# A change to a kernel

A Trainium2 kernel in raw Bass. Each change is traced through the code before it is run; then its result is given, and at the end why.

## The inputs

From the reference program:

~~~python
D_MODEL = 2048
BATCH = 1
SEQ = 256
DEPTH = 2
DEC_BATCH = 8
DEC_SEQ = 1
PAST_LEN = 1024
PAGE_SIZE = 128
CONV_CH = 1024
CONV_WIDTH = 31
CONV_STATE = CONV_WIDTH - 1
MLA_HEADS = 8
QK_NOPE = 128
QK_ROPE = 64
V_DIM = 128
MLA_WIDTH = MLA_HEADS * V_DIM
Q_LORA = 512
KV_LORA = 256
MLA_SCALE = (QK_NOPE + QK_ROPE) ** -0.5
ROPE_BASE = 10000.0
Q_BLOCK = 128
MIX_WIDTH = CONV_CH + MLA_WIDTH
IN_SPLITS = (CONV_CH, CONV_CH, CONV_CH, Q_LORA, KV_LORA, QK_ROPE, MLA_WIDTH)
IN_COLS = 3 * CONV_CH + Q_LORA + KV_LORA + QK_ROPE + MLA_WIDTH
N_MEM = 256
MEM_HEADS = 4
MEM_HEAD_DIM = 128
MEM_WIDTH = MEM_HEADS * MEM_HEAD_DIM
MEM_SCALE = MEM_HEAD_DIM ** -0.5
EPS = 1e-6
kernel_name = "hymba_conformer_mla_memxattn_step"
~~~

The reference program's inputs, by name, type and shape:

~~~text
x_prompt: float32 [1, 256, 2048]
x_sample: float32 [8, 1, 2048]
mem_prompt: float32 [1, 256, 2048]
cache_kv_latent: float32 [80, 2, 128, 256]
cache_k_rope: float32 [80, 2, 128, 64]
state_conv: float32 [8, 2, 30, 1024]
cache_mem_k: float32 [8, 2, 256, 4, 128]
cache_mem_v: float32 [8, 2, 256, 4, 128]
page_table: int32 [8, 8]
norm_mix_pre: float32 [2, 2048]
w_in: float32 [2, 2048, 4928]
conv_w: float32 [2, 31, 1024]
conv_b: float32 [2, 1024]
conv_ln_g: float32 [2, 1024]
conv_ln_b: float32 [2, 1024]
q_norm_g: float32 [2, 512]
w_uq: float32 [2, 512, 8, 192]
kv_norm_g: float32 [2, 256]
w_uk: float32 [2, 256, 8, 128]
w_uv: float32 [2, 256, 8, 128]
w_out: float32 [2, 2048, 2048]
norm_mix_post: float32 [2, 2048]
norm_x_pre: float32 [2, 2048]
norm_mem: float32 [2, 2048]
w_xq: float32 [2, 2048, 4, 128]
w_mk: float32 [2, 2048, 4, 128]
w_mv: float32 [2, 2048, 4, 128]
w_xo: float32 [2, 4, 128, 2048]
norm_x_post: float32 [2, 2048]
~~~

## The kernel

This version passes the check below. Parts that the changes do not touch are left out, as marked.

~~~python
import numpy as np
import concourse.bass as bass
from concourse import mybir
F32 = mybir.dt.float32
F32R = mybir.dt.float32r
I32 = mybir.dt.int32
ALU = mybir.AluOpType
ACT = mybir.ActivationFunctionType
AX = mybir.AxisListType.X
ds = bass.ds
P = 128
D = 2048
KC = D // P
TP = 256
NB = 8
T = TP + NB
L = 2
PAGE, NPAGE = 128, 8
NPHYS = 80
CONV_CH, CW = 1024, 31
CS = CW - 1
CC = CONV_CH // P
H, DN, DR, DV = 8, 128, 64, 128
QL, KVL = 512, 256
SCALE = float((DN + DR) ** -0.5)
NM, MH, MD = 256, 4, 128
# ... lines 27 to 34 left out
G_MIX, G_POST, G_XPRE, G_MEM, G_XPOST, C_B, LN_G, LN_B, G_Q, G_KV = 0, 16, 32, 48, 64, 80, 88, 96, 104, 108
NPAR = 110
NU = 72
NG = 84
U_KPE, U_HEAD, U_MK, U_OUT, U_MV, U_XQ, U_XO = 6, 8, 40, 44, 60, 64, 68
NST = 2
# ... lines 41 to 43 left out
        self.sem, self.n, self.first = nc.alloc_semaphore(name), n, first
    def at(self, l, k):
        return l * self.n + (k + self.first)
class Chain:
    def __init__(self, nc, eng, name, n):
        self.eng, self.sem, self.n, self.k, self.l, self.off = eng, nc.alloc_semaphore(name), n, 0, 0, 0
    def step(self, ins):
        ins.then_inc(self.sem, 1)
        self.k += 1
        return self.k
    def wait(self, k=None):
        self.eng.wait_ge(self.sem, self.l * self.n + (self.off + (self.k if k is None else k)))
NP = NB // 2
PR = 32 + NB
QUADS, NCH = NB // 4, 8
PP = 2
KEYS = PP * PAGE
def build(nc, A, O):
    def sb(name, shape, dt=F32):
        return nc.alloc_sbuf_tensor(name, shape, dt)
    xT = sb("xT", [P, KC, T])
    whi = sb("whi", [P, 2, D], F32R)
    wlo = sb("wlo", [P, 2, D], F32R)
    stage = sb("stage", [P, NST, D])
    ident = sb("ident", [P, P])
    ones = sb("ones", [P, P])
    epsv = sb("epsv", [P, 1])
    cosT = sb("cosT", [P, T])
# ... lines 72 to 81 left out
    rowq = sb("rowq", [P, 8])
    rowr = sb("rowr", [P, 8])
    kvT = sb("kvT", [P, 2, T])
    kpeT = sb("kpeT", [P, T])
# ... lines 86 to 92 stand in the diff
    uext = sb("uext", [P, CS + T])
    sm = sb("sm", [P, 16])
    smD = sb("smD", [P, 2, 8])
    ABYTES = KC * T * 4
    BASE = (nc.sbuf_base + 31) // 32 * 32
    def at(name, shape, off, dt=F32):
        n = int(np.prod(shape[1:])) * 4
        assert BASE + off + n <= nc.sbuf_usable_end, (name, BASE + off + n - nc.sbuf_usable_end)
        return nc.alloc_sbuf_tensor_at(name, shape, dt, offset=BASE + off)
    A0, A1, B0, B1, W = 0, ABYTES, 2 * ABYTES, 3 * ABYTES, 4 * ABYTES
    M = W + 42016
    HALF = ABYTES // 2
    Ahi = at("Ahi", [P, KC, T], A0, F32R)
    Alo = at("Alo", [P, KC, T], A1, F32R)
    Bhi = at("Bhi", [P, KC, T], B0, F32R)
    Blo = at("Blo", [P, KC, T], B1, F32R)
# ... lines 109 to 117 left out
    convY = at("convY", [P, CC, T], B0)
# ... lines 119 to 122 left out
    convctx = at("convctx", [P, CC, NB, CS], W)
# ... lines 124 to 135 left out
    qpr = at("qpr", [P, T], W + 29728)
    qsw = at("qsw", [P, T], W + 30784)
    kvS = at("kvS", [P, 512], W + 31840)
    sS = at("sS", [P, 384], W + 33888)
    pTS = at("pTS", [P, 384], W + 35424)
# ... lines 141 to 160 stand in the diff
    ssq = at("ssq", [P, T], W + 21056)
    mvN = at("mvN", [P, 2, MH, MD], W + 29440)
    mvT = at("mvT", [P, 2, NM], W + 33536)
    mkN = at("mkN", [P, 2, 2, MD], W + 35584)
# ... lines 165 to 181 left out
    U = [bank("U0"), bank("U1")]
    ST = bank("ST")
    HAB = nc.alloc_psum_tensor("HAB", [P, 1024], F32)
    HA, HB = HAB[:, 0:512], HAB[:, 512:1024]
    HC, HD, HE = (bank(n) for n in ("HC", "HD", "HE"))
    allbanks = [U[0], U[1], ST, HA, HB, HC, HD, HE]
    def S(name):
        return nc.alloc_semaphore(name)
    credited = []
    def C(name, n, first=1, natural=False):
        c = Count(nc, name, n, first)
        if not natural:
            credited.append(c)
        return c
    stage_full = [S(f"stage_full{s}") for s in range(NST)]
    split_hi = C("split_hi", NU, NST)
    split_lo = C("split_lo", NU, NST)
    unit_done = C("unit_done", NU, 2)
    u_evac = C("u_evac", NG, 2)
# ... lines 201 to 208 left out
    stat = C("stat", 8, 0, natural=True)
    std = C("std", 7, 0, natural=True)
    rsq = C("rsq", 7, -1, natural=True)
# ... lines 212 to 216 left out
    ctx_load, wuvD_load, wu_load = S("ctx_load"), S("wuvD_load"), S("wu_load")
    ctx_mm, ctx_ev = C("ctx_mm", 4), C("ctx_ev", 4)
    kvt_mm, kvt_ev = C("kvt_mm", 2), C("kvt_ev", 2)
    wkT_mm, wkT_ev, qp_mm, qp_ev, rope_rdy = C("wkT_mm", H), C("wkT_ev", H), C("qp_mm", 4), C("qp_ev", 4), C("rope_rdy", 4)
    qn_mm, qn_ev, kv_mm, kv_ev = C("qn_mm", H), C("qn_ev", H), C("kv_mm", H), C("kv_ev", H)
    sc_mm, ql_mm, ql_ev, m_rdy, ex_rdy, p_rdy = (C(n, H) for n in ("sc_mm", "ql_mm", "ql_ev", "m_rdy", "ex_rdy", "p_rdy"))
# ... lines 223 to 234 stand in the diff
    z_rdy = C("z_rdy", 1)
    ln_act, ln_f, ln_hi, ln_lo = C("ln_act", CC), C("ln_f", CC), C("ln_hi", CC), C("ln_lo", CC)
    ssq_zero, ssq_add = C("ssq_zero", 2), C("ssq_add", 32)
    mn_hi, mn_lo = C("mn_hi", KC), C("mn_lo", KC)
    mn_mm = C("mn_mm", 8)
    mt_mm, mt_ev = C("mt_mm", 8), C("mt_ev", 8)
# ... lines 241 to 244 left out
        C(n, MH) for n in ("xs_mm", "xm_rdy", "xex", "xp_rdy", "xT_mm", "xT_ev", "xv_mm", "xv_ev"))
    kT_mm, kT_act, kT_dve, ys_mm = (C(n, NB) for n in ("kT_mm", "kT_act", "kT_dve", "ys_mm"))
    qm_rdy, ym_rdy, yex, yp_rdy, ypT_mm, ypT_ev, yo_mm, yo_ev, yoT_mm, yoT_ev = (
        C(n, 1) for n in ("qm_rdy", "ym_rdy", "yex", "yp_rdy", "ypT_mm", "ypT_ev", "yo_mm", "yo_ev", "yoT_mm", "yoT_ev"))
    xo_hi, xo_lo = C("xo_hi", 1), C("xo_lo", 1)
    fin_mm, fin_act, fin_dve = S("fin_mm"), S("fin_act"), S("fin_dve")
    st_lat, st_conv, st_y, st_shift = S("st_lat"), S("st_conv"), S("st_y"), S("st_shift")
    st_mk = [S("st_mk0"), S("st_mk1")]
    passed = S("passed")
    def wait_apart(eng, sem, value):
        eng.wait_ge(sem, value)
        eng.sem_inc(passed, 1)
    def bc(ap, shape):
        return ap.to_broadcast(shape)
# ... lines 259 to 266 left out
    w_uv = A["w_uv"].rearrange("l (k p) h e -> p (l k) (h e)", p=P)
# ... lines 268 to 277 left out
    convp_d = O["convp"].rearrange("a l s c -> s (a l) c")
    convs_d = O["convs"].rearrange("b l s c -> b (l s) c")
# ... lines 280 to 286 stand in the diff
        if n == 0:
# ... lines 288 to 295 stand in the diff
            eng.dma_start(cp[e][:, pp, j, :], lat_d[:, ds(page * L + l, 1), :].rearrange("t a r -> t (a r)")
                          ).then_inc(cp_load[hf][e], 16)
    def kt_wait(eng, l, n, k):
        if n and k in (1, 3):
            eng.wait_ge(kt_dve.sem, kt_dve.at(l, 2 * (n - 1) + (k + 1) // 2))
        else:
            eng.wait_ge(kt_act.sem, kt_act.at(l, 3 * n + 3 + k // 2 if n else k + 1))
# ... lines 303 to 307 left out
    def _(sp):
# ... lines 309 to 322 left out
        for l in range(L):
# ... lines 324 to 331 left out
            for j in range(2):
                dst = stage[:, j, 0:8 * DR].rearrange("p (k n) -> p k n", n=DR)
# ... lines 334 to 339 left out
            def load_out(j):
                load(l, U_OUT + j, j % NST, block_of(j % NST), w_out[:, ds(l * KC, KC), j * P:(j + 1) * P])
            load_mk(0)
            load_mk(1)
            load_pages(sp, l, 0, 0)
            load_mk(2)
# ... lines 346 to 359 stand in the diff
                    load(l, U_OUT + 4 + j + i * 4, j % NST, block_of(j % NST),
                         w_out[:, ds(l * KC, KC), ds(i * 512 + (512 + j * P), P)])
            for j in range(4):
                load(l, U_MV + j, j % NST, block_of(j % NST), w_mv[:, ds(l * KC, KC), P * j:P * (j + 1)])
# ... lines 364 to 368 left out
        sp.wait_ge(fin_act, 8)
        sp.wait_ge(fin_dve, 8)
        sp.dma_start(O["yp"].rearrange("a (t p) d -> p (a t) d", p=P), yN[:, :, :]).then_inc(st_y, 16)
# ... lines 372 to 375 left out
    def _(pool):
# ... lines 377 to 392 left out
        for l in range(L):
# ... lines 394 to 402 left out
            def load_up(i, done):
# ... lines 404 to 411 left out
                pool.dma_start(wuv[:, :, :, :].rearrange("p k a b -> p k (a b)"),
                               w_uv[:, ds(l * 2, 2), ds(i * 2 * DV, 2 * DV)]).then_inc(wu_load, 16)
            pool.wait_ge(stat.sem, stat.at(l, 1))
# ... lines 415 to 418 left out
            pool.dma_start(lats_d[:, ds(l, 1), :].rearrange("b a r -> b (a r)"), cnew[:, :]).then_inc(st_lat, 16)
            pool.dma_start(kpes_d[:, ds(l, 1), :].rearrange("b a r -> b (a r)"), kpn[:, :]).then_inc(st_lat, 16)
# ... lines 421 to 436 stand in the diff
                    pool.wait_ge(mfd_lo.sem, mfd_lo.at(l, 1))
                    pool.wait_ge(ln_lo.sem, ln_lo.at(l, CC))
                    wait_apart(pool, st_conv, l * 32 + 32)
# ... lines 440 to 442 left out
                with pool.Fori(0, 8) as i:
                    for e in range(2):
                        if e == 0:
                            pool.wait_ge(ssq_zero.sem, ssq_zero.at(l, half + 1))
                        pool.wait_ge(ssq_add.sem, ssq_add.at(l, i * 2 + (e + 16 * half)))
                        pool.wait_ge(u_evac.sem, u_evac.at(l, i * 2 + (k0 + e + 1)))
# ... lines 449 to 483 left out
    def _(pe):
        mm, tr = nc.tensor.matmul, nc.tensor.transpose
# ... lines 486 to 524 left out
        for l in range(L):
            def unit(u, n, hi, lo, ready=None, kc=KC, k0=0, start=True, stop=True, wide=False):
                s = n % 2
                bk = U[n % 2]
                pe.wait_ge(split_lo.sem, split_lo.at(l, u + 1))
                if start:
                    pe.wait_ge(u_evac.sem, u_evac.at(l, u - 1))
                cols = hi.shape[2]
                for k in range(kc):
                    if ready is not None and k % 4 == 0:
                        ready(k // 4)
                    w = slice(k * P, (k + 1) * P)
                    a = (start and k == 0)
                    z = (stop and k == kc - 1)
                    mm(bk[:, 0:cols], whi[:, s, w], hi[:, k0 + k, :], start=a, stop=False)
# ... lines 540 to 545 stand in the diff
                    waits(k)
                    last = mm(ST[:, 0:T], ones[:, :], x, start=(k == 0), stop=(k == len(tiles) - 1))
                last.then_inc(stat.sem, 1)
            if l:
                sums(1, [yg[:, c, :] for c in range(KC)], 0, lambda k: pe.wait_ge(sq_rdy.sem, sq_rdy.at(l, k // 4 + 1)))
            Ah, Al = Ahi[:, :, :], Alo[:, :, :]
            unit(0, 0, Ah, Al, ready=lambda q: pe.wait_ge(h_lo.sem, h_lo.at(l, q + 1)))
# ... lines 553 to 556 left out
            sums(2, [sqq[:, c, :] for c in range(4)], 1, lambda k: pe.wait_ge(u_evac.sem, u_evac.at(l, k + 1)))
# ... lines 558 to 569 left out
            for q in range(4):
                bk = (HA, HB, HC, HD)[q]
# ... lines 572 to 593 left out
            with pe.Fori(0, 4) as i:
                for e in range(2):
# ... lines 596 to 640 left out
                    for t in range(3):
                        last = tr(HE[:, t * P:(t + 1) * P], sS[:, t * P:(t + 1) * P], ident[:, :])
                    last.then_inc(pT_mm.sem, 1)
                    unit(u + 3, 3, Ah, Al)
                    pe.wait_ge(pT_ev.sem, pT_ev.at(l, h + 1))
# ... lines 646 to 654 stand in the diff
                    elif n:
                        kt_wait(pe, l, n - 1, 3 + k)
                    bk = kt_bank(n, k)
                    for j in range(4):
                        if k < 4:
                            c, pp = k // 2, k % 2
                            src = cp[e][:, pp, j, c * P:(c + 1) * P]
                        else:
                            a, pp = j // 2, j % 2
                            src = kr[e][:, pp, 2 * a:2 * a + 2, :].rearrange("p j r -> p (j r)")
                        last = tr(bk[:, j * P:(j + 1) * P], src, ident[:, :])
                    last.then_inc(kt_mm.sem, 1)
            def scores(n):
                q0, g = n // 4, n % 4
                kt_wait(pe, l, n, 3)
# ... lines 670 to 686 stand in the diff
                pe.wait_ge(dex.sem, dex.at(l, n + 1))
                pe.wait_ge(dpT_ev.sem, dpT_ev.at(l, n))
                if n == 4:
                    pe.wait_ge(doT_ev.sem, doT_ev.at(l, 1))
                for pp in range(PP):
                    last = tr(HD[:, pp * P:(pp + 1) * P], sD[:, pp * P:(pp + 1) * P], ident[:, :])
                if n % 4 == 0:
# ... lines 694 to 700 stand in the diff
                    for j in range(4):
                        o = pp * P + 32 * j
                        last = mm(HE[32 * j:32 * j + NB, 0:KVL], pD[:, o:o + NB], cp[e][:, pp, j, :],
# ... lines 704 to 708 left out
                last.then_inc(do_mm.sem, 1)
# ... lines 710 to 714 left out
            def memory_columns(r):
                if r >= 2:
                    pe.wait_ge(mn_lo.sem, mn_lo.at(l, 2 * r - 2))
                bk = (HD, ST)[r % 2]
                for c in range(2):
                    k = 2 * r + c
                    for t in range(2):
# ... lines 722 to 776 stand in the diff
            for h in range(H):
                for c in range(2):
# ... lines 779 to 805 stand in the diff
            unit(U_XQ, 0, Bhi[:, :, :], Blo[:, :, :], ready=lambda q: pe.wait_ge(h_lo.sem, h_lo.at(l, 5 + q)))
            mem_rows(7)
            def x_scores(h):
                pe.wait_ge(u_evac.sem, u_evac.at(l, U_XQ + h + 1))
# ... lines 810 to 928 left out
    def _(act):
        A_ = nc.scalar.activation
        def copy(out, in_, scale=1.0):
            return A_(out, in_, ACT.Copy, scale=scale)
# ... lines 933 to 953 left out
        def root(stat_k, l, n, scale, cols=T):
            act.wait_ge(stat.sem, stat_k)
            if n is not None:
                act.wait_ge(rsq.sem, n)
            A_(stdS[:, 0:cols], ST[:, 0:cols], ACT.Sqrt, scale=scale, bias=epsv[:, 0:1]).then_inc(std.sem, 1)
        for l in range(L):
            def hi(u, par2, part=None):
# ... lines 961 to 965 left out
                else:
                    dst = whi[:, s, 0:8 * P].rearrange("p (k a n) -> p k a n", a=2, n=DR)
                    src = stage[:, s, 0:8 * DR].rearrange("p (k n) -> p k n", n=DR)
# ... lines 969 to 971 left out
            def step(u, n):
                act.wait_ge(unit_done.sem, unit_done.at(l, u + 1))
# ... lines 974 to 976 left out
            par = parall[:, l, :]
# ... lines 978 to 1033 left out
            with act.Fori(0, 4) as i:
                for e in range(2):
# ... lines 1036 to 1071 left out
                    copy(g2[:, :], U[1][:, 0:T], 0.5).then_inc(u_evac.sem, 1)
                    act.wait_ge(mf_rdy.sem, mf_rdy.at(l, h + 1))
                    act.wait_ge(st_lat, l * 64 + 64)
                    copy(Bhi[:, ds(h + CC, 1), 0:TP].rearrange("p a t -> p (a t)"), mf[:, :]).then_inc(mhi.sem, 1)
            def kt_evac(n, k):
                if k == 0:
                    act.wait_ge(ds_mm.sem, ds_mm.at(l, n))
                act.wait_ge(kt_mm.sem, kt_mm.at(l, 5 * n + k + 1))
                bk = kt_bank(n, k)
# ... lines 1081 to 1088 stand in the diff
                    kt_evac(n, k)
            def d_exp(n):
# ... lines 1091 to 1106 left out
            def ln_scale(c):
                if c >= 2:
                    act.wait_ge(ln_lo.sem, ln_lo.at(l, c - 1))
# ... lines 1110 to 1113 left out
            def ln_upper(c):
                act.wait_ge(ln_f.sem, ln_f.at(l, c + 1))
                copy(Bhi[:, c, :], lnS[c % 2][0][:, :]).then_inc(ln_hi.sem, 1)
            def mk_unit(s):
# ... lines 1118 to 1132 stand in the diff
            for r in range(2, 8):
# ... lines 1134 to 1160 stand in the diff
            ln_upper(0)
            ln_scale(2)
# ... lines 1163 to 1179 stand in the diff
            copy(Bhi[:, CC:KC, TP:T], mfd[:, :, :]).then_inc(mfd_hi.sem, 1)
            act.wait_ge(mfd_lo.sem, mfd_lo.at(l, 1))
            act.wait_ge(ln_lo.sem, ln_lo.at(l, CC))
            act.wait_ge(ssq_zero.sem, ssq_zero.at(l, 1))
            with act.Fori(0, 4) as i:
                for j in range(4):
# ... lines 1186 to 1190 left out
                    A_(yg[:, ds(m, 1), :].rearrange("p a t -> p (a t)"), U[j % 2][:, 0:T], ACT.Copy,
                       scale=par[:, ds(m + G_POST, 1)])
                    A_(sqt[:, j % 2, :], U[j % 2][:, 0:T], ACT.Square).then_inc(u_evac.sem, 1)
            def mem_out(s):
                act.wait_ge(mt_mm.sem, mt_mm.at(l, s + 1))
# ... lines 1196 to 1202 stand in the diff
                if s >= 2:
                    act.wait_ge(mt_mm.sem, mt_mm.at(l, MH + s - 1))
# ... lines 1205 to 1211 stand in the diff
                        act.wait_ge(x_upd.sem, x_upd.at(l, q + 1))
                        A_(yg[:, 4 * q:4 * q + 4, :], xT[:, 4 * q:4 * q + 4, :], ACT.Square).then_inc(sq_rdy.sem, 1)
            root(stat.at(l, 7), l, rsq.at(l, 5), 1.0 / D)
# ... lines 1215 to 1280 left out
        for c in range(0, KC, 2):
            act.wait_ge(fin_mm, c + 1)
            bk = allbanks[c % 8]
# ... lines 1284 to 1286 left out
    def _(dve):
        V = nc.vector
        ch = Chain(nc, dve, "dve_step", CHAIN_LAYER)
# ... lines 1290 to 1312 left out
        for l in range(L):
            ch.l, ch.k, ch.off = l, 0, 0
            def lo(u, par2, part=None):
                s = par2 % 2
                dve.wait_ge(split_hi.sem, split_hi.at(l, u + 1))
                if part is None:
                    ins = V.tensor_tensor(wlo[:, s, :], stage[:, s, :], whi[:, s, :].bitcast(F32), ALU.subtract)
                else:
                    d = wlo[:, s, 0:8 * P].rearrange("p (k a n) -> p k a n", a=2, n=DR)
                    hh = whi[:, s, 0:8 * P].bitcast(F32).rearrange("p (k a n) -> p k a n", a=2, n=DR)
                    src = stage[:, s, 0:8 * DR].rearrange("p (k n) -> p k n", n=DR)
                    V.tensor_tensor(d[:, :, 0, :], src, hh[:, :, 0, :], ALU.subtract)
                    ins = V.tensor_tensor(d[:, :, 1, :], src, hh[:, :, 1, :], ALU.subtract)
                ins.then_inc(split_lo.sem, 1)
# ... lines 1327 to 1342 left out
            par = parall[:, l, :]
            cw = cwall[:, l, :].rearrange("p (c k) -> p c k", k=CW)
# ... lines 1345 to 1404 left out
            rope(kpeT[:, :]).then_inc(kpe_rdy.sem, 1)
            before = ch.k
            with dve.Fori(0, 4) as i:
                ch.off, ch.k = i * CHAIN_PAIR + before, 0
                for e in range(2):
                    h = i * 2 + e
                    u = U_HEAD + 4 * e + i * 8
                    lo(u + 2, 0)
                    if e == 0:
# ... lines 1414 to 1420 stand in the diff
                    lo(u + 3, 1)
                    dve.wait_ge(sc_mm.sem, sc_mm.at(l, h + 1))
                    dve.wait_ge(pT_mm.sem, pT_mm.at(l, h))
                    ch.step(V.tensor_tensor(sS[:, :], HE[:, 0:384], cmask[:, :], ALU.add))
                    ch.wait()
                    V.tensor_reduce(sm[:, 0:1], sS[:, 0:P], AX, ALU.max)
                    ch.step(V.tensor_reduce(sm[:, 1:2], sS[:, P:384], AX, ALU.max))
                    ch.wait()
                    V.tensor_scalar(sm[:, 2:4], sm[:, 0:2], -SCALE, None, ALU.mult).then_inc(m_rdy.sem, 1)
# ... lines 1430 to 1476 left out
            def kt_evac(n, k):
                if k == 1:
                    dve.wait_ge(ds_mm.sem, ds_mm.at(l, n))
                dve.wait_ge(kt_mm.sem, kt_mm.at(l, 5 * n + k + 1))
                V.tensor_copy(KT[:, k // 2, :, (k % 2) * P:(k % 2 + 1) * P],
                              kt_bank(n, k)[:, :].rearrange("p (j n) -> p j n", n=P)).then_inc(kt_dve.sem, 1)
            def d_max(n):
                q, g, e = n // 4, n % 4, n % 2
                dve.wait_ge(ds_mm.sem, ds_mm.at(l, n + 1))
                if g == 0:
                    dve.wait_ge(dpT_mm.sem, dpT_mm.at(l, n))
                    ch.step(V.tensor_tensor(sD[:, KEYS:KEYS + NB], HC[:, KEYS:KEYS + NB], dmask[:, q * NB:(q + 1) * NB], ALU.add))
                    ch.step(V.tensor_reduce(smD[:, e, 0:1], HC[:, 0:KEYS], AX, ALU.max))
                    ch.wait(ch.k - 1)
                    ch.step(V.tensor_reduce(smD[:, e, 1:2], sD[:, KEYS:KEYS + NB], AX, ALU.max))
                    ch.wait()
                    ch.step(V.tensor_tensor(smD[:, e, 6:7], smD[:, e, 0:1], smD[:, e, 1:2], ALU.max))
                else:
                    ch.step(V.tensor_reduce(smD[:, e, 0:1], HC[:, 0:KEYS], AX, ALU.max))
                    ch.wait()
                    ch.step(V.tensor_tensor(smD[:, e, 6:7], smD[:, e, 0:1], smD[:, 1 - e, 6:7], ALU.max))
                ch.wait()
                V.tensor_scalar(smD[:, e, 2:3], smD[:, e, 6:7], -SCALE, None, ALU.mult).then_inc(dm_rdy.sem, 1)
            def d_probs(n):
                dve.wait_ge(dpT_mm.sem, dpT_mm.at(l, n + 1))
                dve.wait_ge(do_mm.sem, do_mm.at(l, n))
                ins = V.tensor_copy(pD[:, 0:KEYS], HD[:, 0:KEYS])
                if n % 4 == 0:
                    ins = V.tensor_copy(pD[0:NB, KEYS:KEYS + P], HD[0:NB, KEYS:KEYS + P])
                ins.then_inc(dpT_ev.sem, 1)
            def d_out(n):
                g, e = n % 4, n % 2
                dve.wait_ge(do_mm.sem, do_mm.at(l, n + 1))
                if g == 0:
                    ch.step(V.tensor_tensor(smD[:, e, 7:8], smD[:, e, 3:4], smD[:, e, 4:5], ALU.add))
                    V.tensor_copy(oR[:, :], HE[:, 0:KVL]).then_inc(do_ev.sem, 1)
                else:
                    ch.wait()
                    ch.step(V.scalar_tensor_tensor(smD[:, e, 7:8], smD[:, 1 - e, 7:8], smD[:, e, 5:6], smD[:, e, 3:4],
                                                   ALU.mult, ALU.add))
                    dve.wait_ge(do_ev.sem, do_ev.at(l, n))
                    V.scalar_tensor_tensor(oR[:, :], oR[:, :], smD[:, e, 5:6], HE[:, 0:KVL], ALU.mult, ALU.add
                                           ).then_inc(do_ev.sem, 1)
            def d_norm(q):
                ch.wait()
                ch.step(V.reciprocal(smD[:, 1, 4:5], smD[:, 1, 7:8]))
                ch.wait()
                dve.wait_ge(do_ev.sem, do_ev.at(l, 4 * q + 4))
                V.tensor_scalar(oR[:, :], oR[:, :], smD[:, 1, 4:5], None, ALU.mult).then_inc(on_rdy.sem, 1)
            def d_latent(q):
                dve.wait_ge(doT_mm.sem, doT_mm.at(l, q + 1))
                V.tensor_copy(OL[:, :, :, 4 * q:4 * q + 4],
# ... lines 1529 to 1536 stand in the diff
                                           par[:, G_MEM + k:G_MEM + k + 1], Ahi[:, k, 0:NM].bitcast(F32),
                                           ALU.mult, ALU.subtract).then_inc(mn_lo.sem, 1)
            def ln_silu(c):
                t, z = lnS[c % 2]
                dve.wait_ge(ln_act.sem, ln_act.at(l, c + 1))
                ch.step(V.scalar_tensor_tensor(t[:, :], t[:, :], 1.0, z[:, :], ALU.add, ALU.mult))
                ch.wait()
                V.tensor_tensor(t[:, :], t[:, :], sgc[:, c, :], ALU.mult).then_inc(ln_f.sem, 1)
            def ln_low(c):
                dve.wait_ge(ln_hi.sem, ln_hi.at(l, c + 1))
                V.tensor_tensor(Blo[:, c, :], lnS[c % 2][0][:, :], Bhi[:, c, :].bitcast(F32), ALU.subtract
                                ).then_inc(ln_lo.sem, 1)
            def chunk(n):
                kt_evac(n, 1)
                kt_evac(n, 3)
# ... lines 1552 to 1596 stand in the diff
            kt_evac(6, 3)
# ... lines 1598 to 1605 stand in the diff
            kt_evac(7, 3)
            ln_low(2)
# ... lines 1608 to 1625 stand in the diff
            V.tensor_tensor(mfd[:, :, :].rearrange("p h b -> p (h b)"), HA[:, 0:H * NB],
                            SGD[:, :, :].rearrange("p h b -> p (h b)"), ALU.mult).then_inc(mfd_rdy.sem, 1)
            dve.wait_ge(mfd_hi.sem, mfd_hi.at(l, 1))
            V.tensor_tensor(Blo[:, CC:KC, TP:T], mfd[:, :, :], Bhi[:, CC:KC, TP:T].bitcast(F32), ALU.subtract
                            ).then_inc(mfd_lo.sem, 1)
# ... lines 1631 to 1731 left out
        for c in range(1, KC, 2):
            dve.wait_ge(fin_mm, c + 1)
            bk = allbanks[c % 8]
# ... lines 1735 to 1741 left out
    half = DR // 2
# ... lines 1743 to 1765 left out
    ins = {k: nc.dram_tensor("in_" + k, v.shape, mybir.dt.from_np(v.dtype), kind="ExternalInput").ap()
           for k, v in arrays.items()}
# ... lines 1768 to 1771 left out
~~~

## The check

Each version is built for the chip and then run in the instruction-level simulator with its race detector on. The run must end, and the outputs must be finite and agree with the reference within bounds. A version can fail by a data race, a semaphore race, a deadlock, NaN or inf, wrong values, a read of memory that it has not written, or a refusal by the build. The simulator fills memory that was never written with NaN and refuses most reads of bytes that still belong to an earlier tile.

## Change 1, to the kernel above

~~~diff
--- before.py
+++ after.py
@@ -86,7 +86,7 @@
     cnew = sb("cnew", [NB, KVL])
     kpn = sb("kpn", [NB, DR])
     QLt = sb("QLt", [P, 2, NB, H])
-    QPt = sb("QPt", [DR, NB, H])
+    QPt = sb("QPt", [P, NB, H])
     OL = sb("OL", [P, 2, H, NB])
     SGD = sb("SGD", [P, H, NB])
     UT = sb("UT", [P, CC, CS + NB])
@@ -141,20 +141,21 @@
     wukTS = at("wukTS", [P, 256], W + 36960)
     kpO = at("kpO", [P, 2, DR], W + 37984)
     wuv = at("wuv", [P, 2, 2, DV], W + 38496)
-    cp = [at(f"cp{e}", [P, PP, 4, KVL], W + 8192 + 10240 * e) for e in range(2)]
-    kr = [at(f"kr{e}", [P, PP, 4, DR], W + 16384 + 10240 * e) for e in range(2)]
-    KT = at("KT", [P, 2, 4, KEYS], W + 28672)
-    KTr = at("KTr", [DR, 4, KEYS], W + 36864)
+    CPO = (W + 9856, W + 20096, M + 4096)
+    cp = [at(f"cp{e}", [P, PP, 4, KVL], CPO[e]) for e in range(3)]
+    kr = [at(f"kr{e}", [P, PP, 4, DR], CPO[e] + 8192) for e in range(3)]
+    KT = at("KT", [P, 2, 4, KEYS], W + 30336)
+    KTr = at("KTr", [P, 2, KEYS], W + 38528)
     sD = at("sD", [P, KEYS + NB], W + 40960)
     dred = at("dred", [P, CC, NB], W + 7680)
-    wuvD = at("wuvD", [P, 2, H * DV], W)
+    wuvD = at("wuvD", [P, 2, H * DV], M + 4096)
     mfd = at("mfd", [P, H, NB], W + 34496)
-    uT = at("uT", [CS + NB, CONV_CH], A1 + 12 * T * 4)
+    uT = at("uT", [CS + NB, CONV_CH], W)
+    lnS = [[at(f"lnS{s}{e}", [P, T], W + 2112 * s + 1056 * e) for e in range(2)] for s in range(2)]
+    lnq = at("lnq", [P, 4, T], W + 4224)
     mkT = at("mkT", [P, MH, NM], M)
-    lnS = [[at(f"lnS{s}{e}", [P, T], M + 4096 + 2112 * s + 1056 * e) for e in range(2)] for s in range(2)]
-    lnq = at("lnq", [P, 4, T], M + 8320)
-    pD = at("pD", [P, KEYS + P], M + 12544)
-    oR = at("oR", [P, KVL], M + 14080)
+    pD = at("pD", [P, KEYS + P], M + 14336)
+    oR = at("oR", [P, KVL], M + 15872)
     yg = at("yg", [P, KC, T], W)
     HF = at("HF", [P, 2, 4, T], W + 16896)
     sqt = at("sqt", [P, 2, T], W + 18944)
@@ -223,12 +224,12 @@
     pT_mm, pT_ev, att_mm, mf_rdy, mhi, mlo = (C(n, H) for n in ("pT_mm", "pT_ev", "att_mm", "mf_rdy", "mhi", "mlo"))
     glu, sgc_done, sgm_done, conv_done = C("glu", H), C("sgc_done", H), C("sgm_done", H), C("conv_done", H)
     dconv = C("dconv", 1)
-    ut_mm, ut_ev = C("ut_mm", 2), C("ut_ev", 1)
-    cp_load = [[S(f"cp_load{hf}_{e}") for e in range(2)] for hf in range(2)]
+    ut_mm, ut_ev = C("ut_mm", 2), C("ut_ev", 2)
+    cp_load = [[S(f"cp_load{hf}_{e}") for e in range(3)] for hf in range(2)]
     kt_mm, kt_act, kt_dve = C("kt_mm", 5 * NCH), C("kt_act", 3 * NCH + 2), C("kt_dve", 2 * NCH - 2)
-    d_zero = C("d_zero", 1)
     ds_mm, dm_rdy, dex, dpT_mm, dpT_ev, do_mm, do_ev = (
         C(n, NCH) for n in ("ds_mm", "dm_rdy", "dex", "dpT_mm", "dpT_ev", "do_mm", "do_ev"))
+    qp_both = C("qp_both", 1)
     on_rdy, doT_mm, doT_ev = C("on_rdy", QUADS), C("doT_mm", QUADS), C("doT_ev", QUADS)
     o8_mm, mfd_rdy, mfd_hi, mfd_lo = C("o8_mm", 1), C("mfd_rdy", 1), C("mfd_hi", 1), C("mfd_lo", 1)
     yc_rdy, ycsq, mean_rdy, ln_half = C("yc_rdy", 1), C("ycsq", 2), C("mean_rdy", 1), C("ln_half", 1)
@@ -280,7 +281,7 @@
     state_d = A["state_conv"].rearrange("b l s c -> b (l s) c")
     state_s = A["state_conv"].rearrange("b l s c -> s (b l) c")
     def load_pages(eng, l, n, hf):
-        q, g, e = n // 4, n % 4, n % 2
+        q, g, e = n // 4, n % 4, n % 3
         slots = [(j, pp) for j in (2 * hf, 2 * hf + 1) for pp in range(PP)]
         at_ = [(4 * q + j) * NPAGE + PP * g + pp for j, pp in slots]
         pages = [eng.value_load(ptab[0:1, k:k + 1], min_val=0, max_val=NPHYS - 1) for k in at_]
@@ -288,8 +289,10 @@
             wait_apart(eng, kv_mm.sem, kv_mm.at(l, H))
         elif n == 1:
             wait_apart(eng, conv_done.sem, conv_done.at(l, H))
+        elif n == 2:
+            wait_apart(eng, mn_mm.sem, mn_mm.at(l, 8))
         else:
-            wait_apart(eng, do_mm.sem, do_mm.at(l, n - 1))
+            wait_apart(eng, do_mm.sem, do_mm.at(l, n - 2))
         for (j, pp), page in zip(slots, pages):
             eng.dma_start(kr[e][:, pp, j, :], kr_d[:, ds(page * L + l, 1), :].rearrange("t a r -> t (a r)")
                           ).then_inc(cp_load[hf][e], 16)
@@ -346,14 +349,14 @@
             load_mk(3)
             load_pages(sp, l, 1, 0)
             load_pages(sp, l, 2, 0)
-            load_out(0)
             load_pages(sp, l, 3, 0)
             load_pages(sp, l, 4, 0)
-            load_out(1)
+            load_out(0)
             load_pages(sp, l, 5, 0)
             load_pages(sp, l, 6, 0)
+            load_out(1)
+            load_pages(sp, l, 7, 0)
             load_out(2)
-            load_pages(sp, l, 7, 0)
             load_out(3)
             with sp.Fori(0, 3) as i:
                 for j in range(4):
@@ -421,16 +424,16 @@
             with pool.Fori(0, 3) as i:
                 load_up(i + 1, i * 2 + 2)
             load_pages(pool, l, 0, 1)
-            wait_apart(pool, ut_ev.sem, ut_ev.at(l, 1))
+            for n in range(1, 4):
+                load_pages(pool, l, n, 1)
+            wait_apart(pool, ut_ev.sem, ut_ev.at(l, 2))
             pool.dma_start(convp_d[:, ds(l, 1), :].rearrange("s a c -> s (a c)"), uT[0:CS, :]).then_inc(st_conv, 16)
             pool.dma_start(convs_d[:, ds(l * CS + CS - 1, 1), :].rearrange("b a c -> b (a c)"), uT[CS:CS + NB, :]
                            ).then_inc(st_conv, 16)
-            for n in range(1, 4):
-                load_pages(pool, l, n, 1)
-            wait_apart(pool, dconv.sem, dconv.at(l, 1))
-            pool.dma_start(wuvD[:, :, :], w_uv[:, ds(l * 2, 2), :]).then_inc(wuvD_load, 16)
             for n in range(4, NCH):
                 load_pages(pool, l, n, 1)
+            wait_apart(pool, do_mm.sem, do_mm.at(l, 6))
+            pool.dma_start(wuvD[:, :, :], w_uv[:, ds(l * 2, 2), :]).then_inc(wuvD_load, 16)
             def sum_squares(k0, half):
                 pool.wait_ge(stat.sem, stat.at(l, 0 if half == 0 else 6))
                 if half == 0:
@@ -540,6 +543,20 @@
                     mm(bk[:, 0:cols], whi[:, s, w], lo[:, k0 + k, :], start=False, stop=False)
                     last = mm(bk[:, 0:cols], wlo[:, s, w], hi[:, k0 + k, :], start=False, stop=z)
                 last.then_inc(unit_done.sem, 1)
+            def part(u, n, hi, lo, k0, k1):
+                s = n % 2
+                bk = U[s]
+                if k0 == 0:
+                    pe.wait_ge(split_lo.sem, split_lo.at(l, u + 1))
+                    pe.wait_ge(u_evac.sem, u_evac.at(l, u - 1))
+                for k in range(k0, k1):
+                    w = slice(k * P, (k + 1) * P)
+                    o = bk[:, 0:hi.shape[2]]
+                    mm(o, whi[:, s, w], hi[:, k, :], start=(k == 0), stop=False)
+                    mm(o, whi[:, s, w], lo[:, k, :], start=False, stop=False)
+                    last = mm(o, wlo[:, s, w], hi[:, k, :], start=False, stop=(k == KC - 1))
+                if k1 == KC:
+                    last.then_inc(unit_done.sem, 1)
             def sums(n, tiles, prev, waits):
                 pe.wait_ge(std.sem, std.at(l, prev))
                 for k, x in enumerate(tiles):
@@ -646,9 +663,9 @@
                     mm(HC[:, 0:TP], kvS[:, TP:TP + P], pTS[:, 0:TP], start=True, stop=False)
                     mm(HC[:, P:TP], kvS[:, TP + P:TP + 2 * P], pTS[:, TP:TP + P], start=False, stop=True).then_inc(att_mm.sem, 1)
             def keys(n):
-                e = n % 2
+                e = n % 3
                 for hf in range(2):
-                    pe.wait_ge(cp_load[hf][e], 128 * ((l * NCH + n) // 2 + 1))
+                    pe.wait_ge(cp_load[hf][e], 128 * (l * (3, 3, 2)[e] + n // 3 + 1))
                 for k in range(5):
                     if k >= 2:
                         kt_wait(pe, l, n, k - 2)
@@ -670,17 +687,19 @@
                 kt_wait(pe, l, n, 4)
                 pe.wait_ge(dex.sem, dex.at(l, n))
                 if n == 0:
-                    pe.wait_ge(d_zero.sem, d_zero.at(l, 1))
+                    pe.wait_ge(qp_both.sem, qp_both.at(l, 1))
                 for c in range(3):
                     for j in range(4):
-                        q = QLt[:, c, 4 * q0 + j, :] if c < 2 else QPt[:, 4 * q0 + j, :]
-                        kk = KT[:, c, j, :] if c < 2 else KTr[:, j, :]
+                        r = slice(DR * (j % 2), DR * (j % 2) + DR)
+                        q = QLt[:, c, 4 * q0 + j, :] if c < 2 else QPt[r, 4 * q0 + j, :]
+                        kk = KT[:, c, j, :] if c < 2 else KTr[r, j // 2, :]
                         last = mm(HC[32 * j:32 * j + NB, 0:KEYS], q, kk, start=(c == 0), stop=(c == 2))
                 if g == 0:
                     for c in range(3):
                         for j in range(4):
-                            q = QLt[:, c, 4 * q0 + j, :] if c < 2 else QPt[:, 4 * q0 + j, :]
-                            kk = kvT[:, c, TP:T] if c < 2 else kpeT[0:DR, TP:T]
+                            r = slice(DR * (j % 2), DR * (j % 2) + DR)
+                            q = QLt[:, c, 4 * q0 + j, :] if c < 2 else QPt[r, 4 * q0 + j, :]
+                            kk = kvT[:, c, TP:T] if c < 2 else kpeT[r, TP:T]
                             last = mm(HC[32 * j:32 * j + NB, KEYS:KEYS + NB], q, kk, start=(c == 0), stop=(c == 2))
                 last.then_inc(ds_mm.sem, 1)
             def probs(n):
@@ -694,7 +713,7 @@
                     last = tr(HD[0:NB, KEYS:KEYS + P], sD[:, KEYS:KEYS + NB], ident[:, :])
                 last.then_inc(dpT_mm.sem, 1)
             def values(n):
-                e, g = n % 2, n % 4
+                e, g = n % 3, n % 4
                 pe.wait_ge(dpT_ev.sem, dpT_ev.at(l, n + 1))
                 pe.wait_ge(do_ev.sem, do_ev.at(l, n))
                 for pp in range(PP):
@@ -722,55 +741,65 @@
                         o = c * NM + t * P
                         last = tr(bk[:, o:o + P], memN[t][:, k * P:(k + 1) * P], ident[:, :])
                 last.then_inc(mn_mm.sem, 1)
-            def normed_memory(q):
-                pe.wait_ge(mn_lo.sem, mn_lo.at(l, 4 * q + 4))
-            def mem_unit(u, n, ready=None):
-                unit(u, n, Ahi[:, :, 0:NM], Alo[:, :, 0:NM], ready=ready)
+            def mk(i):
+                s, k0 = i // 4, 4 * (i % 4)
+                if s == 0:
+                    pe.wait_ge(mn_lo.sem, mn_lo.at(l, k0 + 4))
+                part(U_MK + s, s, Ahi[:, :, 0:NM], Alo[:, :, 0:NM], k0, k0 + 4)
+            def new_columns(q):
+                if q:
+                    pe.wait_ge(ut_ev.sem, ut_ev.at(l, q))
+                for c in range(4):
+                    last = tr(ST[0:CS + NB, c * P:(c + 1) * P], UT[:, 4 * q + c, :], ident[:, :])
+                last.then_inc(ut_mm.sem, 1)
+            def squares_sum(half):
+                pe.wait_ge(ycsq.sem, ycsq.at(l, half + 1))
+                for c in range(4):
+                    last = mm(ST[:, 0:T], ones[:, :], lnq[:, c, :], start=(half == 0 and c == 0), stop=(half == 1 and c == 3))
+                last.then_inc((ln_half if half == 0 else stat).sem, 1)
             keys(0)
             pe.wait_ge(mf_rdy.sem, mf_rdy.at(l, H))
             wait_apart(pe, ql_ev.sem, ql_ev.at(l, H))
-            for q in range(2):
-                for c in range(4):
-                    last = tr((HC, HD)[q][0:CS + NB, c * P:(c + 1) * P], UT[:, 4 * q + c, :], ident[:, :])
-                last.then_inc(ut_mm.sem, 1)
-            scores(0)
             pe.wait_ge(mem_scl, l + 1)
             pe.wait_ge(std.sem, std.at(l, 3))
-            pe.wait_ge(ut_ev.sem, ut_ev.at(l, 1))
-            for r in range(8):
+            memory_columns(0)
+            memory_columns(1)
+            scores(0)
+            for r in range(2, 8):
                 memory_columns(r)
             def chunk(n):
                 keys(n)
+                mk(2 * n - 2)
                 probs(n - 1)
                 scores(n)
                 values(n - 1)
+                mk(2 * n - 1)
             chunk(1)
-            mem_unit(U_MK, 0, normed_memory)
+            pe.wait_ge(conv_done.sem, conv_done.at(l, H))
+            new_columns(0)
             chunk(2)
+            new_columns(1)
+            pe.wait_ge(ut_ev.sem, ut_ev.at(l, 2))
             pe.wait_ge(dconv.sem, dconv.at(l, 1))
-            pe.wait_ge(conv_done.sem, conv_done.at(l, H))
             sums(4, [convY[:, c, :] for c in range(CC)], 3, lambda k: None)
             chunk(3)
-            mem_unit(U_MK + 1, 1)
+            pe.wait_ge(mean_rdy.sem, mean_rdy.at(l, 1))
+            squares_sum(0)
             chunk(4)
-            pe.wait_ge(mean_rdy.sem, mean_rdy.at(l, 1))
-            for c in range(4):
-                pe.wait_ge(ycsq.sem, ycsq.at(l, 1))
-                last = mm(ST[:, 0:T], ones[:, :], lnq[:, c, :], start=(c == 0), stop=False)
-            last.then_inc(ln_half.sem, 1)
+            squares_sum(1)
             outputs(0)
             chunk(5)
-            for c in range(4):
-                pe.wait_ge(ycsq.sem, ycsq.at(l, 2))
-                last = mm(ST[:, 0:T], ones[:, :], lnq[:, c, :], start=False, stop=(c == 3))
-            last.then_inc(stat.sem, 1)
-            mem_unit(U_MK + 2, 2)
             chunk(6)
             chunk(7)
-            mem_unit(U_MK + 3, 3)
             probs(NCH - 1)
+            mk(14)
             values(NCH - 1)
+            mk(15)
             outputs(1)
+            def out_part(j, k0, k1):
+                part(U_OUT + j, j, Bhi[:, :, :], Blo[:, :, :], k0, k1)
+            pe.wait_ge(ln_lo.sem, ln_lo.at(l, CC))
+            out_part(0, 0, CC)
             kt_wait(pe, l, NCH - 1, 3)
             pe.wait_ge(doT_ev.sem, doT_ev.at(l, 2))
             pe.wait_ge(wuvD_load, l * 16 + 16)
@@ -779,27 +808,29 @@
                     last = mm(HA[:, h * NB:(h + 1) * NB], wuvD[:, c, h * DV:(h + 1) * DV], OL[:, c, h, :],
                               start=(c == 0), stop=(c == 1))
             last.then_inc(o8_mm.sem, 1)
-            def branches(q):
-                if q == 0:
-                    pe.wait_ge(ln_lo.sem, ln_lo.at(l, CC))
-                if q == 2:
-                    pe.wait_ge(mlo.sem, mlo.at(l, H))
-                    pe.wait_ge(mfd_lo.sem, mfd_lo.at(l, 1))
-            with pe.Fori(0, 4) as i:
+            out_part(1, 0, CC)
+            pe.wait_ge(mlo.sem, mlo.at(l, H))
+            pe.wait_ge(mfd_lo.sem, mfd_lo.at(l, 1))
+            out_part(0, CC, KC)
+            out_part(1, CC, KC)
+            for j in range(2, 4):
+                out_part(j, 0, KC)
+            with pe.Fori(0, 3) as i:
                 for j in range(4):
-                    unit(U_OUT + j + i * 4, j, Bhi[:, :, :], Blo[:, :, :], ready=branches if j == 0 else None)
+                    unit(U_OUT + 4 + j + i * 4, j, Bhi[:, :, :], Blo[:, :, :])
             def mem_rows(s):
                 src = mkT[:, s, :] if s < MH else mvT[:, s % 2, :]
                 pe.wait_ge(u_evac.sem, u_evac.at(l, U_MK + s + 1 if s < MH else U_MV + s - MH + 1))
-                pe.wait_ge(mt_ev.sem, mt_ev.at(l, s))
+                if s:
+                    pe.wait_ge(mt_ev.sem, mt_ev.at(l, s - 1))
                 for t in range(2):
-                    last = tr(HC[:, t * P:(t + 1) * P], src[:, t * P:(t + 1) * P], ident[:, :])
+                    last = tr((HC, HE)[s % 2][:, t * P:(t + 1) * P], src[:, t * P:(t + 1) * P], ident[:, :])
                 last.then_inc(mt_mm.sem, 1)
             for s in range(4):
-                mem_unit(U_MV + s, s)
+                unit(U_MV + s, s, Ahi[:, :, 0:NM], Alo[:, :, 0:NM])
                 if s == 0:
                     sums(6, [ssq[:, :]], 4, lambda k: pe.wait_ge(ssq_add.sem, ssq_add.at(l, 16)))
-                for r in ((0, 1), (2, 3), (4, 5), (6,))[s]:
+                for r in ((0, 1), (2, 3, 4), (5,), (6,))[s]:
                     mem_rows(r)
             sums(7, [yg[:, c, :] for c in range(KC)], 5,
                  lambda k: pe.wait_ge(sq_rdy.sem, sq_rdy.at(l, 4 + k // 4 + 1)))
@@ -1081,8 +1112,7 @@
                 if k < 4:
                     ins = copy(KT[:, k // 2, :, (k % 2) * P:(k % 2 + 1) * P], bk[:, :].rearrange("p (j n) -> p j n", n=P))
                 else:
-                    for o in range(2):
-                        ins = copy(KTr[:, o:4:2, :], bk[DR * o:DR * o + DR, :].rearrange("p (a n) -> p a n", n=KEYS))
+                    ins = copy(KTr[:, :, :], bk[:, :].rearrange("p (a n) -> p a n", n=KEYS))
                 ins.then_inc(kt_act.sem, 1)
             def d_keys(n):
                 for k in (0, 2, 4):
@@ -1118,15 +1148,19 @@
                 step(U_MK + s, s)
                 hi(U_MK + s + 2, s)
                 copy(mkT[:, s, :], U[s % 2][:, 0:NM]).then_inc(u_evac.sem, 1)
+            def new_columns(q):
+                act.wait_ge(ut_mm.sem, ut_mm.at(l, q + 1))
+                if q == 0:
+                    act.wait_ge(dconv.sem, dconv.at(l, 1))
+                copy(uT[:, 512 * q:512 * (q + 1)], ST[0:CS + NB, :]).then_inc(ut_ev.sem, 1)
+            def squares(half):
+                if half == 0:
+                    act.wait_ge(yc_rdy.sem, yc_rdy.at(l, 1))
+                else:
+                    act.wait_ge(ln_half.sem, ln_half.at(l, 1))
+                A_(lnq[:, :, :], convY[:, 4 * half:4 * half + 4, :], ACT.Square).then_inc(ycsq.sem, 1)
             for k in range(5):
                 kt_evac(0, k)
-            for q in range(2):
-                act.wait_ge(ut_mm.sem, ut_mm.at(l, q + 1))
-                ins = copy(uT[:, 512 * q:512 * (q + 1)], (HC, HD)[q][0:CS + NB, :])
-            ins.then_inc(ut_ev.sem, 1)
-            act.wait_ge(ut_ev.sem, ut_ev.at(l, 1))
-            copy(HC[:, 0:T], cosT[:, :], 0.0)
-            copy(HE[:, 0:T], cosT[:, :], 0.0).then_inc(d_zero.sem, 1)
             mem_upper(0)
             mem_upper(1)
             d_exp(0)
@@ -1134,27 +1168,23 @@
                 mem_upper(r)
             d_keys(1)
             d_exp(1)
-            mk_unit(0)
+            new_columns(0)
             d_keys(2)
             d_exp(2)
+            mk_unit(0)
+            new_columns(1)
             d_keys(3)
-            def squares(half):
-                if half == 0:
-                    act.wait_ge(yc_rdy.sem, yc_rdy.at(l, 1))
-                else:
-                    act.wait_ge(ln_half.sem, ln_half.at(l, 1))
-                A_(lnq[:, :, :], convY[:, 4 * half:4 * half + 4, :], ACT.Square).then_inc(ycsq.sem, 1)
             d_exp(3)
             squares(0)
-            mk_unit(1)
             d_keys(4)
             d_exp(4)
             squares(1)
+            mk_unit(1)
+            root(stat.at(l, 5), l, rsq.at(l, 3), 1.0 / CONV_CH)
             d_keys(5)
             d_exp(5)
-            root(stat.at(l, 5), l, rsq.at(l, 3), 1.0 / CONV_CH)
-            mk_unit(2)
             act.wait_ge(z_rdy.sem, z_rdy.at(l, 1))
+            act.wait_ge(st_conv, l * 32 + 32)
             ln_scale(0)
             ln_scale(1)
             d_keys(6)
@@ -1163,17 +1193,18 @@
             d_exp(6)
             ln_upper(1)
             ln_scale(3)
+            mk_unit(2)
             d_keys(7)
             ln_upper(2)
             ln_scale(4)
             d_exp(7)
             ln_upper(3)
             ln_scale(5)
-            mk_unit(3)
             ln_upper(4)
             ln_scale(6)
             ln_upper(5)
             ln_scale(7)
+            mk_unit(3)
             ln_upper(6)
             ln_upper(7)
             act.wait_ge(mfd_rdy.sem, mfd_rdy.at(l, 1))
@@ -1196,7 +1227,7 @@
                 if s >= 2:
                     act.wait_ge(st_mk[s % 2], l * 64 + 16 * (s // 2 if s < MH else 2))
                 dst = mkN[:, s % 2, :, :] if s < MH else mvN[:, :, s - MH, :]
-                copy(dst, HC[:, 0:2 * P].rearrange("p (t n) -> p t n", n=MD)).then_inc(mt_ev.sem, 1)
+                copy(dst, (HC, HE)[s % 2][:, 0:NM].rearrange("p (t n) -> p t n", n=MD)).then_inc(mt_ev.sem, 1)
             for s in range(4):
                 step(U_MV + s, s)
                 hi(U_MV + s + 2, s)
@@ -1205,7 +1236,7 @@
                 copy(mvT[:, s % 2, :], U[s % 2][:, 0:NM]).then_inc(u_evac.sem, 1)
                 if s == 0:
                     root(stat.at(l, 6), l, rsq.at(l, 4), 1.0 / D)
-                for r in ((0, 1), (2, 3), (4, 5), (6,))[s]:
+                for r in ((0, 1), (2, 3, 4), (5,), (6,))[s]:
                     mem_out(r)
                 if s >= 2:
                     for q in (0, 1) if s == 2 else (2, 3):
@@ -1414,7 +1445,7 @@
                         dve.wait_ge(qp_ev.sem, qp_ev.at(l, i + 1))
                         rope(qpr[:, :]).then_inc(rope_rdy.sem, 1)
                         dve.wait_ge(rope_rdy.sem, rope_rdy.at(l, i + 1))
-                    V.tensor_copy(QPt[:, :, ds(h, 1)].rearrange("p b a -> p (b a)"), qpr[DR * e:DR * e + DR, TP:T])
+                    V.tensor_copy(QPt[0:DR, :, ds(h, 1)].rearrange("p b a -> p (b a)"), qpr[DR * e:DR * e + DR, TP:T])
                     dve.wait_ge(conv_done.sem, conv_done.at(l, h))
                     V.tensor_copy(cwh[:, 0:CW], cw[:, ds(h, 1), :].rearrange("p a k -> p (a k)"))
                     ch.step(V.tensor_copy(cwh[:, CW:CW + 1], par[:, ds(h + C_B, 1)]))
@@ -1529,8 +1560,6 @@
                               HD[:, 0:KVL].rearrange("p (c j x) -> p c x j", c=2, x=32)[:, :, 0:NB, :]).then_inc(doT_ev.sem, 1)
             def mem_lower(r):
                 dve.wait_ge(mn_hi.sem, mn_hi.at(l, 2 * r + 2))
-                if r == 6:
-                    dve.wait_ge(st_conv, l * 32 + 32)
                 for c in range(2):
                     k = 2 * r + c
                     V.scalar_tensor_tensor(Alo[:, k, 0:NM], (HD, ST)[r % 2][:, c * NM:(c + 1) * NM],
@@ -1552,45 +1581,55 @@
                 d_probs(n - 1)
                 d_max(n)
                 d_out(n - 1)
+            def fresh_conv():
+                ch.step(V.tensor_tensor(convctx[:, :, :, :].rearrange("p c b s -> p c b s"), convctx[:, :, :, :],
+                                        bc(cw[:, :, 0:CS].unsqueeze(2), [P, CC, NB, CS]), ALU.mult))
+                ch.wait()
+                ch.step(V.tensor_reduce(dred[:, :, :].rearrange("p c b -> p (c b)"),
+                                        convctx[:, :, :, :].rearrange("p c b s -> p (c b) s"), AX, ALU.add))
+                ch.wait()
+                ch.step(V.tensor_tensor(convctx[:, :, :, 0].rearrange("p c b -> p c b"), UT[:, :, CS:CS + NB],
+                                        bc(cw[:, :, CS:CS + 1], [P, CC, NB]), ALU.mult))
+                ch.wait()
+                ch.step(V.tensor_tensor(dred[:, :, :], dred[:, :, :], convctx[:, :, :, 0], ALU.add))
+                ch.wait()
+                V.tensor_tensor(convY[:, :, TP:T], dred[:, :, :], bc(par[:, C_B:C_B + CC].unsqueeze(2), [P, CC, NB]), ALU.add
+                                ).then_inc(dconv.sem, 1)
             dve.wait_ge(conv_done.sem, conv_done.at(l, H))
+            V.tensor_copy(QPt[DR:2 * DR, :, :], QPt[0:DR, :, :]).then_inc(qp_both.sem, 1)
+            mem_lower(0)
+            mem_lower(1)
             d_max(0)
-            for r in range(8):
+            for r in range(2, 8):
                 mem_lower(r)
             chunk(1)
-            ch.step(V.tensor_tensor(convctx[:, :, :, :].rearrange("p c b s -> p c b s"), convctx[:, :, :, :],
-                                    bc(cw[:, :, 0:CS].unsqueeze(2), [P, CC, NB, CS]), ALU.mult))
-            ch.wait()
-            ch.step(V.tensor_reduce(dred[:, :, :].rearrange("p c b -> p (c b)"),
-                                    convctx[:, :, :, :].rearrange("p c b s -> p (c b) s"), AX, ALU.add))
-            ch.wait()
-            ch.step(V.tensor_tensor(convctx[:, :, :, 0].rearrange("p c b -> p c b"), UT[:, :, CS:CS + NB],
-                                    bc(cw[:, :, CS:CS + 1], [P, CC, NB]), ALU.mult))
-            ch.wait()
-            ch.step(V.tensor_tensor(dred[:, :, :], dred[:, :, :], convctx[:, :, :, 0], ALU.add))
-            ch.wait()
-            V.tensor_tensor(convY[:, :, TP:T], dred[:, :, :], bc(par[:, C_B:C_B + CC].unsqueeze(2), [P, CC, NB]), ALU.add
-                            ).then_inc(dconv.sem, 1)
+            fresh_conv()
+            chunk(2)
             lo(U_MK + 2, 0)
-            chunk(2)
+            kt_evac(3, 1)
+            kt_evac(3, 3)
             dve.wait_ge(stat.sem, stat.at(l, 4))
             dve.wait_ge(kv_rdy.sem, kv_rdy.at(l, 1))
             V.tensor_scalar(rs[:, :], ST[:, 0:T], -1.0 / CONV_CH, None, ALU.mult).then_inc(mean_rdy.sem, 1)
             dve.wait_ge(mean_rdy.sem, mean_rdy.at(l, 1))
-            dve.wait_ge(dconv.sem, dconv.at(l, 1))
             V.tensor_tensor(convY[:, :, :], convY[:, :, :], bc(rs[:, :].unsqueeze(1), [P, CC, T]), ALU.add
                             ).then_inc(yc_rdy.sem, 1)
-            chunk(3)
-            lo(U_MK + 3, 1)
+            d_probs(2)
+            d_max(3)
+            d_out(2)
             chunk(4)
             d_norm(0)
             d_latent(0)
-            chunk(5)
+            lo(U_MK + 3, 1)
+            kt_evac(5, 1)
+            kt_evac(5, 3)
             recip(4)
-            dve.wait_ge(yc_rdy.sem, yc_rdy.at(l, 1))
+            d_probs(4)
+            d_max(5)
             dve.wait_ge(ycsq.sem, ycsq.at(l, 2))
             V.tensor_tensor(convY[:, :, :], convY[:, :, :], bc(rs[:, :].unsqueeze(1), [P, CC, T]), ALU.mult
                             ).then_inc(z_rdy.sem, 1)
-            lo(U_MK + 4, 0)
+            d_out(4)
             ln_silu(0)
             ln_silu(1)
             kt_evac(6, 1)
@@ -1598,8 +1637,8 @@
             ln_low(0)
             d_probs(5)
             d_max(6)
+            ln_silu(2)
             d_out(5)
-            ln_silu(2)
             ln_low(1)
             ln_silu(3)
             kt_evac(7, 1)
@@ -1608,18 +1647,19 @@
             d_probs(6)
             d_max(7)
             d_out(6)
+            lo(U_MK + 4, 0)
             ln_silu(4)
             ln_low(3)
             ln_silu(5)
-            lo(U_MK + 5, 1)
+            d_probs(7)
             ln_low(4)
             ln_silu(6)
-            d_probs(7)
             d_out(7)
             d_norm(1)
             ln_low(5)
             ln_silu(7)
             d_latent(1)
+            lo(U_MK + 5, 1)
             ln_low(6)
             ln_low(7)
             dve.wait_ge(o8_mm.sem, o8_mm.at(l, 1))
~~~

### Trace

1. Hunks in order.
- QPt grows to P partitions. SBUF moves: three page slots `CPO`, KT, KTr, wuvD, uT, lnS, lnq, pD, oR.
- ut_ev counts 2; cp_load gains a third slot; `d_zero` goes; `qp_both` arrives.
- `load_pages` uses n % 3 and waits `do_mm` n-2; SP and Pool orders change.
- PE gains `part`, `mk`, `new_columns` (ST) and `squares_sum`; keys/scores/values are re-indexed; the output units are split; mem_rows alternates HC/HE.
- ACT: KTr in one copy, new_columns, mk_unit moved, an `st_conv` wait. DVE: upper QPt copy, fresh_conv, reordered work.

2. Layout bytes. ABYTES = 16896. Slot 0 is W+9856..20096, slot 1 W+20096..30336, KT (8192) W+30336..38528, KTr (2048) ..40576, sD W+40960..42016 = M. Slot 2 is M+4096..14336, pD ..15872, oR ..16896. These are disjoint. lnS fills W..4224 and lnq W+4224..8448, below slot 0. The end of oR moves from M+15104 to M+16896; the full total cannot be formed because other allocations are left out.

3. Does slot 1 trample qpr (W+29728..30784)? Its load waits `conv_done.at(l, H)`. On DVE the QPt copy from qpr for h=7 and the wait `sc_mm.at(l, h + 1)`, which covers PE's h=7 scores, precede the h=7 convolution, so qpr is dead by then. Slot 0 now takes W+18432..20096 after only `kv_mm` H. What else stood there is in left-out lines; nothing printed conflicts.

4. Do uT, lnq and lnS at W overwrite convctx (7680 bytes) or dred (to 7936) too early? ACT's uT write waits `dconv.at(l, 1)`, incremented after the last dred read. lnq is written after yc_rdy, itself after dconv through stat 4. lnS overlaps uT, and `act.wait_ge(st_conv, l * 32 + 32)` before `ln_scale(0)` covers both stores. The removed `r == 6` wait is unnecessary, since uT has left A1.

5. Page counts. Per layer slots 0, 1 and 2 serve (0,3,6), (1,4,7) and (2,5). Each half issues 4 pages x 2 DMAs x 16 = 128. The wait `128 * (l * (3, 3, 2)[e] + n // 3 + 1)` gives for l=0 n=0: 128; n=5: 256; for l=1 n=2: 384, n=7: 768. All match. Reuse: n=3 waits `do_mm` 1, n=7 waits 5, that is values(n-3). n=2 waits mn_mm 8. wuvD over slot 2 waits `do_mm` 6, values(5), the last user.

6. KTr and QPt. The transpose puts page pair (2a, 2a+1) on partitions 0-63 and 64-127, columns a*256 + pp*128. The copy keeps that; scores reads `KTr[r, j // 2, :]` with r on j % 2: j=3 reads 64-127, a=1. QPt's upper half is copied after conv_done H, later in DVE order than the last lower write, and PE waits qp_both. kpeT's upper rows: the weight split writes both `a` halves and `rope(kpeT[:, :])` covers all rows, so they exist.

7. Are row tiles 0 and 64 into HC a collision? Consecutive c=2 matmuls have j=0 in quadrant 0, j=1 in quadrant 1. The Trainium skill's PSUM page reports the measured error for different row tiles in one bank and quadrant; each quadrant here meets only one half-row tile. The page also quotes the vendor's broader bank-wide caution for different row tiles, so a little doubt remains.

8. With d_zero gone, rows 32j+8..32j+31 of HC and HE keep old data. HC[:, 0:256] and HE[:, 0:384] were written on all partitions by head attention and pT transposes. HC columns 256..263 depend on the head stage, whose lines are partly left out. Finite leftovers stay in their own rows: after the transpose pD is read only at `o:o+NB`, and d_latent takes 0:NB.

9. HD and ST reuse. memory_columns(r) for r≥2 waits mn_lo 2r-2: r=2 needs 2, r=7 needs 12. probs(0) writes HD after keys(1), whose k=3 waits DVE's kt_evac(1,1), after mem_lower(7). new_columns(0) takes ST after the same; new_columns(1) waits ut_ev 1, sums(4) waits ut_ev 2, squares_sum(0) waits mean_rdy. squares_sum(1) continues the open ST group with no printed ST write between.

10. Parts. mk(0..3) is unit 40 in U0, mk(4..7) 41 in U1, mk(12..15) 43. Chunks 1-7 issue mk 0..13, then 14 and 15. Unit 42 begins in chunk 5: needs split_lo 43 (DVE after chunk 2) and unit 40's evacuation (mk_unit(0) after d_exp(2)). Unit 43 begins in chunk 7: lo(43) stands after d_latent(0), mk_unit(1) before root. Output parts 0 and 1 use U0 and U1, so the interleaved groups do not share a bank; unit_done rises in order.

11. Deadlock, first: ACT new_columns(0) needs fresh_conv, after DVE chunk(1), which needs only d_exp(1) and earlier. Middle: yc_rdy lies before d_probs(2), while sums(4) precedes keys(3) on PE. ln_half precedes chunk(4), needing squares(0) after d_exp(3). Late: mk_unit(2) needs mk(11), after values(5), which needs d_probs(5); DVE reaches it after ln_low(0), whose ln_upper(0) is before d_exp(6). Last: ln_low(2) needs ln_upper(2) after d_keys(7), itself after mk_unit(2); its stage is load_out(0), ahead of page 5 on SP. load_out(1) needs lo(43), independent of page 7. ln_silu(7) needs ln_scale(7), before mk_unit(3); lo(45) needs mk_unit(3), which needs mk(15), before outputs(1). No cycle.

12. mem_rows. s=2 waits mt_ev for one evacuation, s=7 for six: the same bank's previous tenant. Row 4 moves into s=1; it needs unit U_MV evacuated, done in s=0. ACT's mvT rewrite at s=2 waits mt_mm 5, reached in s=1. mem_out(4) now waits earlier for two st_mk[0] stores; the storing lines are left out, as are later HE users after row 7.

13. Removed waits. yc_rdy before the convY multiply is implied by ycsq 2; dconv before the mean add is implied by stat 4, since PE waited dconv before sums(4).

14. Weighing: no printed line gives a failure. Possible faults are a hidden tenant of W+18432..20096, or HE after row 7, either a data race. The riskiest new access is the stale-row read of HC, closed on 0:256 by the head attention writes and on 256:264 only by inference from the head stage's left-out lines. A pass is forecast.

Verdict before the run: it passes the check (chance of passing: 73 in 100).

### Result

The version passed the check. It also gave the right result on a Trainium2 chip.

## Why change 1 passed

A near version failed with a data race:

~~~text
PsumBankConflict: PSUM bank conflict (core 0): Activation READ(HC) and the earlier PE WRITE(HC) both use PSUM bank 5, partitions 0-31, and nothing orders them: the earlier instruction is PE instruction #3631 and engine Activation is only synchronized with PE instructions through #3629.
Prior Instruction I-6192 :  PE Matmult out=[dt.float32@HC_set+384:[[512, 128], [1, 128]]] in=[dt.float32@ident_set:[[128, 128], [1, 128]], dt.float32@mkT_108_set+384:[[1024, 128], [1, 128]]] start_tensor_calc=True stop_tensor_calc=True is_transpose=True tile_size=(128, 128) tile_position=(0, 0)  update:S[mt_mm]++1
[cut]
~~~

From that version to this one:

~~~diff
--- before.py
+++ after.py
@@ -825,6 +825,5 @@
                     pe.wait_ge(mt_ev.sem, mt_ev.at(l, s - 1))
                 for t in range(2):
-                    o = s % 2 * NM + t * P
-                    last = tr(HC[:, o:o + P], src[:, t * P:(t + 1) * P], ident[:, :])
+                    last = tr((HC, HE)[s % 2][:, t * P:(t + 1) * P], src[:, t * P:(t + 1) * P], ident[:, :])
                 last.then_inc(mt_mm.sem, 1)
             for s in range(4):
@@ -1229,5 +1228,5 @@
                     act.wait_ge(st_mk[s % 2], l * 64 + 16 * (s // 2 if s < MH else 2))
                 dst = mkN[:, s % 2, :, :] if s < MH else mvN[:, :, s - MH, :]
-                copy(dst, HC[:, s % 2 * NM:(s % 2 + 1) * NM].rearrange("p (t n) -> p t n", n=MD)).then_inc(mt_ev.sem, 1)
+                copy(dst, (HC, HE)[s % 2][:, 0:NM].rearrange("p (t n) -> p t n", n=MD)).then_inc(mt_ev.sem, 1)
             for s in range(4):
                 step(U_MV + s, s)
~~~

The easiest place to break was `mem_rows`. The change relaxes its wait from `mt_ev.at(l, s)` to `mt_ev.at(l, s - 1)`, so row s may be transposed while ACT is still evacuating row s-1. It holds because of `(HC, HE)[s % 2]` on both PE and ACT: s=1 writes HE while HC is read, and s=2 returns to HC only after one evacuation.

The near version has the same relaxed wait but puts odd rows in the other half of HC, through `o = s % 2 * NM + t * P`. The printed write goes to HC+384 and reads mkT+384, which is s=1, t=1 (256+128). PE #3631 is therefore the second transpose of row 1. ACT is synchronized only through #3629, likely the last transpose of row 0, so the reader is likely `mem_out(0)`, on columns 0 to 255.

The columns are disjoint but the bank is one. The deciding rule, in the message and in the Trainium skill's PSUM page, is that two engines must be ordered per bank and 32-partition quadrant, not per address. The older kernel was protected by waiting for all s evacuations. The near version on a chip: not run; that page measures such pairs as `PSUM_COLLISION`.

The trace in hindsight. The forecast was right. Step 12 decided the riskiest point: "s=2 waits mt_ev for one evacuation, s=7 for six: the same bank's previous tenant", which recounts correctly, since row 5 is the sixth evacuation and used HE. The final weighing ranked the stale rows of HC above it.

Steps 3, 8, 12 and 14 leaned on left-out lines: tenants of W+18432..20096, HC columns 256 to 263, the `st_mk` stores, and HE after row 7. The pass settles these for this version under the checker. The chip's right result is a separate observation; it supports step 7's two row tiles in one bank but different quadrants in this run, without proving the vendor's wider caution empty.

To carry over. When a wait is relaxed so that one engine refills PSUM while another still drains the previous tile, check that the two tiles lie in different banks (or quadrants), not merely different columns. Then count that the remaining wait covers the last tenant of the same bank.
